# A change to a kernel

A Trainium2 kernel in raw Bass. Each change is traced through the code before it is run; then its result is given, and at the end why.

## The inputs

From the reference program:

~~~python
D_MODEL = 1024
BATCH = 1
SEQ = 512
DEPTH = 1
HEAD_DIM = 64
SCALE = HEAD_DIM ** -0.5
EPS = 1e-6
NEG = -1e30
DIL_PAIRS = ((128, 1), (512, 4), (2048, 16))
N_DIL_GROUPS = len(DIL_PAIRS)
HEADS_A = 8
WIDTH_A = N_DIL_GROUPS * HEADS_A * HEAD_DIM
OUT_A = HEADS_A * HEAD_DIM
ROT_DIM_A = HEAD_DIM // 4
THETA_PARTIAL = 500000.0
HEADS_B_Q = 8
HEADS_B_KV = 2
WIDTH_B_Q = HEADS_B_Q * HEAD_DIM
WIDTH_B_KV = HEADS_B_KV * HEAD_DIM
OUT_B = WIDTH_B_Q
Q_BLOCK = 128
GRID_W = 64
THETA_AXIAL = 10000.0
N_BRANCHES = 2
IN_COLS = 3 * WIDTH_A + WIDTH_B_Q + 2 * WIDTH_B_KV + N_BRANCHES * D_MODEL
N_EXPERTS = 32
TOP_K = 4
D_FF = 1024
SWIGLU_LIMIT = 7.0
SWIGLU_ALPHA = 1.702
EXPERT_BLOCK = 128
DEPTH_2 = 2
CHUNK = 64
NEG_INF = -1e30
N_BRANCH = 3
BR_WIDTH = 512
SGU_BLOCK = 128
SGU_GROUPS = 8
SGU_GROUP_DIM = BR_WIDTH // SGU_GROUPS
MLA_HEADS = 8
MLA_NOPE = 64
MLA_ROPE = 32
MLA_V = 64
MLA_QK = MLA_NOPE + MLA_ROPE
MLA_Q_RANK = 256
MLA_KV_RANK = 128
ROPE_BASE = 10000.0
def setup_inputs(seed=0):
    out = dict(first_inputs(seed))
    for name, value in second_inputs(seed + 1).items():
        if name != "x":
            out[name + "_2"] = value
    return out
def setup_inputs(seed=0):
    import zlib
    import numpy as np
    out = dict(_drawn_inputs(seed))
    spreads = {}
    factors = {'b_gate': 6.055,
     'kn_a': 4.745,
     'qn_b': 3.036,
     'b_gate_up': 3.193,
     'b_down': 3.562,
     'sgu_ln_b_2': 5.314,
     'mla_q_norm_g_2': 5.081,
     'mla_kv_norm_g_2': 3.425}
    for name, (base, spread) in spreads.items():
        noise = np.random.default_rng([zlib.crc32(name.encode()), seed]).standard_normal(out[name].shape)
        drawn = base * np.exp(spread * noise) if base else spread * noise
        out[name] = __import__('jax').numpy.asarray(drawn.astype(out[name].dtype))
    for name, factor in factors.items():
        out[name] = (out[name] * factor).astype(out[name].dtype)
    return out
~~~

## The kernel

This version passes the check below. Parts that the changes do not touch are left out, as marked.

~~~python
from contextlib import ExitStack
import numpy as np
import concourse.bass as bass
from concourse import mybir
P = 128
S = 512
TT = S // P
D = 1024
E = 64
EPS = 1e-6
NEG = -1e30
ATT_SCALE = E ** -0.5
DILATIONS = ((128, 1), (512, 4), (2048, 16))
GRID_W = 64
NE, TOPK = 32, 4
# ... lines 16 to 18 left out
MLA_SCALE = 96 ** -0.5
# ... lines 20 to 26 left out
def rope_tables(dim, theta, pos):
    half = dim // 2
    inv = (theta ** (-(np.arange(half, dtype=np.float32) / np.float32(half)))).astype(np.float32)
    ang = pos.astype(np.float32)[:, None] * inv[None, :]
    c, s = np.cos(ang).astype(np.float32), np.sin(ang).astype(np.float32)
# ... lines 32 to 60 stand in the diff
        ("ident", np.eye(P)), ("ropeA_c", tiled(ca)), ("ropeA_s", tiled(sa)),
        ("ropeB_c", tiled(np.concatenate([rc, cc], 1))), ("ropeB_s", tiled(np.concatenate([rs, cs], 1))),
# ... lines 63 to 71 left out
class At(dict):
    def of(self, name):
        return self.get(name, 0)
    def step(self, by, times=1):
        for k, v in by.items():
            self[k] = self.of(k) + times * v
    def inside(self, i, by):
        c = At(self)
        for k, v in by.items():
            c[k] = self.of(k) + i * v
        return c
def build(nc, A, out):
    ctx = ExitStack()
    with ctx:
        consts = constant_parts()
        AR = ctx.enter_context(nc.sbuf_tensor("arena", [P, 53200], F32))
        PS = ctx.enter_context(nc.psum_tensor("banks", [P, 8, 512], F32))
# ... lines 89 to 91 left out
        X, HT, W, CON = 0, 4096, 8192, 12288
        off = CON
        CO = {}
        for n, a in consts:
            CO[n] = off
            off += a.shape[1]
        NCONST = off - CON
# ... lines 99 to 105 stand in the diff
        SC = off
        PTS = SC + 3072
# ... lines 108 to 119 stand in the diff
            return AR[p0:p0 + p, o:o + a * b].rearrange("p (a b) -> p a b", a=a)
        def v3(o, a, b, c, p=P, p0=0):
            return AR[p0:p0 + p, o:o + a * b * c].rearrange("p (a b c) -> p a b c", a=a, b=b)
        def dyn(o, n, p=P, p0=0):
            return AR[p0:p0 + p, bass.ds(o, n)]
        ident = v(CO["ident"], P)
        x3 = v2(X, TT, D)
        hT = v2(HT, 8, S)
# ... lines 128 to 134 stand in the diff
                 "y_rdy rsc_rdy tok_rdy scattered bdown_in comb0 comb1 comb2 comb3 fin_mm x_out "
                 "ws_in ws_rdy sgu_mm sgu_in ln_sd lat_ms lat_sd lat_rdy "
                 "bias_rows0 bias_rows1 seen post_ms post_sd "
                 "pe_done act_done dve_done pool_done").split()
        SEM = {n: ctx.enter_context(nc.semaphore(n)) for n in names}
# ... lines 140 to 143 left out
        def up(count):
            return count + BASE
        def apart(eng, count):
            if not isinstance(count, int):
                eng.sem_inc(SEM["seen"])
        V, AC, G, PE = nc.vector, nc.scalar, nc.gpsimd, nc.tensor
# ... lines 150 to 157 left out
        def sp_after(sp, c):
            for other in ("pe", "act", "dve", "pool"):
                sp.wait_ge(SEM[other + "_done"], c.of("fence"))
                apart(sp, c.of("fence"))
# ... lines 162 to 192 left out
        def tr_pe(pe, c, k, ins):
# ... lines 194 to 196 left out
            for q, a in enumerate(ins):
# ... lines 198 to 200 left out
                last = PE.transpose(PS[0:m, 4 + k % 4, q * P:q * P + a.shape[0]], a, ident)
            last.then_inc(SEM["tr"], 1)
        def tr_out(eng, who, c, k, dst, cnt, m=P):
# ... lines 204 to 209 stand in the diff
                V.tensor_copy(dst, src).then_inc(SEM["tr_free"], 1)
        def dense_sp(sp, c, k, src):
            T = c.of("T") + k
            for h in range(2):
                for dst, s_ in [src(h)]:
                    if h == 0:
                        sp.wait_ge(SEM["w0_free"], up(T))
# ... lines 217 to 221 left out
        def dense_pe(pe, c, k, lhsT, kt, ncols, before=None, moving=None):
            T = c.of("T") + k
            for h in range(2):
                pe.wait_ge(SEM["w0_in" if h == 0 else "w1_in"], 16 * T + 16)
                apart(pe, 16 * T + 16)
                for tt in range(TT):
# ... lines 228 to 236 left out
                    else:
                        for q in range(kt // 2):
                            kk = h * (kt // 2) + q
                            if moving:
                                last = PE.matmul(PS[:, tt], Wh[h][:, q, tt * P:(tt + 1) * P], moving(kk),
                                                 start=(kk == 0), stop=(kk == kt - 1))
                            else:
                                last = PE.matmul(PS[:, tt, 0:ncols], lhsT(kk, tt), Wh[h][:, q, 0:ncols],
                                                 start=(kk == 0), stop=(kk == kt - 1))
                    if h == 1:
                        last.then_inc(SEM["mm"], 1)
                if h == 0:
                    last.then_inc(SEM["w0_free"], 1)
        def unit(c, k, tt):
            return 4 * (c.of("T") + k) + tt + 1
# ... lines 252 to 258 stand in the diff
            def sp_(sp, c):
                sp_after(sp, c)
                sp.dma_start(v(GROW, D), gain(c).partition_broadcast(P)).then_inc(SEM["grow_in"], 16)
# ... lines 262 to 265 left out
            def act_(act, c):
# ... lines 267 to 269 left out
                for tt in range(TT):
                    if tt + 1 < TT:
                        square(tt + 1)
                    act.wait_ge(SEM["norm_ms"], up(c.of("norm_ms") + tt + 1))
                    apart(act, c.of("norm_ms") + tt + 1)
# ... lines 275 to 281 stand in the diff
                    apart(dve, c.of("norm_sq") + tt + 1)
                    m = ss[:, tt:tt + 1]
                    V.tensor_scalar(m, m, 1.0 / D, EPS, ALU.mult, ALU.add).then_inc(SEM["norm_ms"], 1)
# ... lines 285 to 296 left out
            def pe_(pe, c):
                for tt in range(TT):
                    pe.wait_ge(SEM["norm_h"], up(c.of("norm_h") + tt + 1))
                    apart(pe, c.of("norm_h") + tt + 1)
                    for q in range(2):
                        tr_pe(pe, c, 2 * tt + q, [hb[:, tt, (4 * q + a) * P:(4 * q + a + 1) * P] for a in range(4)])
# ... lines 303 to 306 left out
        def rotate(dst, src, tc, ts, nh, nb, half, paired=False):
# ... lines 308 to 364 left out
                    V.tensor_tensor(st, st, cfg["gain"](c, k).unsqueeze(1).to_broadcast([P, nh, E]), ALU.mult)
# ... lines 366 to 372 left out
        QKT, VA, QBT, KBT, VB, OA, OB = (BIG + o for o in (0, 12288, 18432, 20480, 20992, 21504, 23552))
# ... lines 374 to 384 left out
                "gain": lambda c, k: dyn(GAINS + (c.of("tile") + k) * E, E)}
# ... lines 386 to 393 left out
        QKC = {"tr": 4, "T": 1, "qk_ms": 4, "qk_sd": 4, "qk_ready": 4, "tile": 1}
        def constants():
            def sp_(sp, c):
                sp.dma_start(x3, A["x"].rearrange("b (t p) d -> p (b t) d", p=P)).then_inc(SEM["const_in"], 16)
                sp.dma_start(v(CON, NCONST), A["consts"]).then_inc(SEM["const_in"], 16)
                sp.dma_start(v(GAINS, 512), A["qk_gains"].partition_broadcast(P)).then_inc(SEM["const_in"], 16)
                sp.dma_start(v(RVAL, 16).bitcast(I32), A["assignment"]).then_inc(SEM["mask_in"], 16)
                sp.dma_start(v(MASKA, MW // 2).bitcast(BF16), A["masks"]).then_inc(SEM["mask_in"], 16)
# ... lines 402 to 404 left out
        def project_first():
# ... lines 406 to 423 left out
            def sp_(sp, c):
                for i in range(0, 6):
                    dense_sp(sp, c.inside(i, QKC), 0, lambda h: rows(w_in, 8, h, i * 512, 512))
                dense_sp(sp, c, 6, lambda h: rows(w_in, 8, h, 4608, 512))
                dense_sp(sp, c, 7, lambda h: rows(w_in, 8, h, 5120, 256))
# ... lines 429 to 436 left out
            def v_act(act, c):
                for i in range(0, 3):
                    ci = c.inside(i, {"T": 1})
                    for tt in range(TT):
                        act.wait_ge(SEM["mm"], up(unit(ci, 0, tt)))
                        apart(act, unit(ci, 0, tt))
                        AC.activation(dyn(VA + tt * 1536 + i * 512, 512), PS[:, tt], ACT.Copy).then_inc(SEM["ev"], 1)
            def v_dve(dve, c):
# ... lines 445 to 672 stand in the diff
                    for tt in range(TT):
                        for q in range(F // 4):
# ... lines 675 to 680 stand in the diff
            def dve_(dve, c):
                for k, tt, q, src, dst in units():
# ... lines 683 to 695 stand in the diff
            base = B + 4096 + (2048 if nbr == 3 else 0)
            PJ = base + 8192
            GS = PJ + 2048
            KC = {"T": 2 * nbr, "sig": 4 * nbr}
            def sp_(sp, c0):
# ... lines 701 to 728 left out
            def dve_(dve, c0):
# ... lines 730 to 733 left out
                for n in range(0, 2):
                    c = c0.inside(n, KC)
                    for b in range(nbr):
# ... lines 737 to 742 left out
                        def apply(tt):
# ... lines 744 to 751 left out
                            V.tensor_tensor(m, m, g, ALU.add).then_inc(SEM["applied"], 1)
# ... lines 753 to 756 left out
                        apply(TT - 1)
# ... lines 758 to 764 stand in the diff
                    dense_sp(sp, c0.inside(n, {"T": 1}), 0, lambda h: rows(w_out(c0), 8, h, n * 512, 512))
            def pe_(pe, c0):
                for n in range(0, 2):
                    dense_pe(pe, c0.inside(n, {"T": 1}), 0, lambda kk, tt: mT[:, kk, tt * P:(tt + 1) * P], 8, 512)
            return sp_, pe_
        def out_stage(mT, w_out):
            sp_, pe_ = out_products(mT, w_out)
            def dve_(dve, c0):
# ... lines 773 to 781 left out
        GATES, GT, BT = R + 2560, R + 2624, R + 3200
        WR = BIG + 8192
        TAB = QST
        BE, BOFF, NBLK, FEW = SM + 64, SM + 128, SM + 192, SM + 256
        def router_stage():
# ... lines 787 to 789 left out
            M = v2(R + 768, TT, NE)
# ... lines 791 to 824 left out
            def act_(act, c):
                act.wait_ge(SEM["top_rdy"], up(1))
                AC.activation(e4, e4, ACT.Exp).then_inc(SEM["top_exp"], 1)
                act.wait_ge(SEM["logit_mm"], up(2))
                AC.activation(v(GT, S, NE), PS[0:NE, 3], ACT.Copy)
            def dve_(dve, c):
# ... lines 831 to 873 left out
                J = MAXBLK + 1
# ... lines 875 to 1007 left out
                def copy_T(n):
                    act.wait_ge(SEM["xt"], up(n))
                    apart(act, n)
                    AC.activation(v(XT, D), PS[:, 4:6].rearrange("p a b -> p (a b)"), ACT.Copy).then_inc(SEM["xt_free"], 1)
# ... lines 1012 to 1098 left out
        def combine_stage():
            BD = W
# ... lines 1101 to 1124 left out
                        V.drain()
            return Stage({}, sp=sp_, pe=pe_, dve=dve_)
# ... lines 1127 to 1133 stand in the diff
        def wl(name):
            return lambda c: A[name][bass.ds(c.of("layer"), 1)].rearrange("o a b -> (o a) b")
        w2 = wl("w_in_2")
        def dense_hT(k0, cols, across=()):
            def sp_(sp, c):
                for k, (c0, n) in enumerate(cols):
                    dense_sp(sp, c, k0 + k, lambda h: rows(w2(c), 8, h, c0, n))
            def pe_(pe, c):
                for k, (c0, n) in enumerate(cols):
                    dense_pe(pe, c, k0 + k, lambda kk, tt: hT[:, kk, tt * P:(tt + 1) * P], 8, n,
                             moving=(lambda kk: hT[:, kk]) if k in across else None)
# ... lines 1145 to 1228 left out
        QM, KV, DN, CQT, CKVT, LROW, MQT, MKT = (LB + o for o in (0, 3072, 8192, 9856, 10880, 11392, 11776, 15872))
        def latent_stages():
# ... lines 1231 to 1233 left out
            def sp_(sp, c):
                sp_after(sp, c)
                sp.dma_start(v(LROW, 384), A["mla_norms"][bass.ds(c.of("layer"), 1)].rearrange("o w -> (o w)").partition_broadcast(P)).then_inc(
                    SEM["bdown_in"], 16)
                sp0(sp, c)
# ... lines 1239 to 1339 left out
            def copy3(who, par):
                def run(eng, c):
                    for k, tt, hq, src, dst in heads():
                        if k % 2 == par:
                            eng.wait_ge(SEM["tr_free"], up(c.of("tr") + k))
                            apart(eng, c.of("tr") + k)
                            tr_out(eng, who, c, k, v2(dst, 8, S, 96)[:, 4 * hq:4 * hq + 4, tt * P:(tt + 1) * P], 4, 96)
                return run
# ... lines 1348 to 1363 stand in the diff
            sp0, pe_ = dense_hT(0, [(c0s, 512), (c0s + 512, 512), (c0s + 1024, 512), (c0s + 1536, 512)],
                                across=(0, 1, 3))
            def sp_(sp, c):
                sp_after(sp, c)
                sp0(sp, c)
            def act_(act, c):
                for k in range(4):
                    for tt in range(TT):
# ... lines 1372 to 1376 left out
                        else:
                            AC.activation(v(SC + 512 * tt, 512), PS[:, tt], ACT.Copy)
                            AC.activation(v(YC + 512 * tt, 512), PS[:, tt], ACT.Sigmoid).then_inc(SEM["ev"], 1)
            def dve_(dve, c):
                dve.wait_ge(SEM["ev"], up(unit(c, 3, 3)))
                apart(dve, unit(c, 3, 3))
                V.tensor_tensor(v(YC, 2048), v(YC, 2048), v(SC, 2048), ALU.mult)
# ... lines 1384 to 1415 stand in the diff
            sq = v(SM + 8, 8)
            yo = v2(YO, TT, D)
            def sp_(sp, c):
                sp_after(sp, c)
                sp.dma_start(v(GROW, D), A["post_g_2"][bass.ds(c.of("layer"), 1)].rearrange("o w -> (o w)").partition_broadcast(P)).then_inc(
                    SEM["grow_in"], 16)
                products_sp(sp, c)
            def act_(act, c):
# ... lines 1424 to 1455 left out
        dilated, grouped = attention_first()
        merge_1, turn_merged_1, mT = merge_stage(
# ... lines 1458 to 1460 left out
        norm_ffn = norm_stage(lambda c: A["norm_ffn_g"], BIG, want_h2=True)
# ... lines 1462 to 1468 stand in the diff
        YT = [v2(LB, 4, S), v2(YB, 4, S), v2(YC, 4, S)]
# ... lines 1470 to 1645 left out
def lay_out(inputs):
    f = {k: np.ascontiguousarray(a) for k, a in inputs.items()}
    cat = np.concatenate
# ... lines 1649 to 1654 stand in the diff
    m["qk_gains"] = cat([f["qn_a"].reshape(-1), f["kn_a"].reshape(-1), f["qn_b"], f["kn_b"]])
    m["b_gate_up_T"] = f["b_gate_up"].reshape(NE, 16, P).transpose(2, 0, 1).reshape(P, NE * 16)
# ... lines 1657 to 1660 left out
    r, cc = np.arange(P)[:, None], np.arange(256)[None, :]
# ... lines 1662 to 1673 left out
    A = {k: nc.dram_tensor(f"in_{k}", a.shape, mybir.dt.from_np(a.dtype), kind="ExternalInput").ap() for k, a in m.items()}
# ... lines 1675 to 1678 left out
~~~

## The check

Each version is built for the chip and then run in the instruction-level simulator with its race detector on. The run must end, and the outputs must be finite and agree with the reference within bounds. A version can fail by a data race, a semaphore race, a deadlock, NaN or inf, wrong values, a read of memory that it has not written, or a refusal by the build. The simulator fills memory that was never written with NaN and refuses most reads of bytes that still belong to an earlier tile.

## Change 1, to the kernel above

~~~diff
--- before.py
+++ after.py
@@ -32,29 +32,24 @@
     return np.concatenate([c, c], 1), np.concatenate([-s, s], 1)
 def tiled(a):
     return a.reshape(TT, P, -1).transpose(1, 0, 2).reshape(P, -1)
+def residue_order():
+    return np.arange(S).reshape(P, 4).T.reshape(-1)
+WIDE = S + 2 * P
 def window_masks():
-    t = np.arange(S)
-    ok = []
-    for window, dil in DILATIONS:
-        d = t[None, :] - t[:, None]
-        ok.append((d % dil == 0) & (np.abs(d) <= (window // (2 * dil)) * dil))
+    t = residue_order()
+    d = t[None, :] - t[:, None]
+    ok = [(d % dil == 0) & (np.abs(d) <= (window // (2 * dil)) * dil) for window, dil in DILATIONS]
     cols = []
     for i in range(TT):
         r = slice(i * P, (i + 1) * P)
-        lo, hi = near(i)
-        cols.append(np.concatenate([ok[2][r], ok[1][r], ok[0][r, lo * P:hi * P]], 1))
+        cols.append(np.concatenate([ok[0][r], ok[1][r, r], ok[2][r, r]], 1))
     return np.where(np.concatenate(cols, 1), 0.0, NEG).astype(np.float32)
-def near(i):
-    return max(0, i - 1), min(TT, i + 2)
-def width_a(i):
-    lo, hi = near(i)
-    return 2 * S + (hi - lo) * P
 def constant_parts():
-    t = np.arange(S)
+    t, o = np.arange(S), residue_order()
     r = np.arange(P)
-    ca, sa = rope_tables(16, 500000.0, t)
-    rc, rs = rope_tables(32, 10000.0, t // GRID_W)
-    cc, cs = rope_tables(32, 10000.0, t % GRID_W)
+    ca, sa = rope_tables(16, 500000.0, o)
+    rc, rs = rope_tables(32, 10000.0, o // GRID_W)
+    cc, cs = rope_tables(32, 10000.0, o % GRID_W)
     cm, sm = rope_tables(32, 10000.0, t)
     chunk = np.where((r[None, :] // 64) <= (r[:, None] // 64), 0.0, NEG)
     parts = [
@@ -99,7 +94,7 @@
         GAINS = off
         off += 512
         MASKA = off
-        MW = sum(width_a(i) for i in range(TT))
+        MW = TT * WIDE
         off += MW // 2
         RVAL = off
         off += 16
@@ -108,12 +103,8 @@
         QST = PTS + 1536
         SM = QST + 1536
         GROW = SM + 1024
-        KST = GROW
         BIG = GROW + 1536
         LB = BIG + 6144
-        VST = [SM + 256, SM + 512]
-        VST3 = [SM + 256, BIG + 25600]
-        assert VST3[1] + 768 <= 53200, (BIG, LB)
         def v(o, n, p=P, p0=0):
             return AR[p0:p0 + p, o:o + n]
         def v2(o, a, b, p=P, p0=0):
@@ -128,7 +119,7 @@
         Wh = [v2(W, 4, 512), v2(W + 2048, 4, 512)]
         names = ("const_in mask_in grow_in norm_sq norm_ms norm_sd norm_h tr tr_free "
                  "w0_in w1_in w0_free mm ev qk_ms qk_sd qk_ready "
-                 "staged qk sm p_rdy normed v_staged pt_rdy pt_free pv o_done "
+                 "biased qk sm p_rdy normed pt_rdy pt_free pv o_done "
                  "gb_in sig_in sig_out applied "
                  "h2_out logit_mm top_rdy top_exp sel_rdy pos_mm addr_rdy list_in listed gathered gmat_rdy table_rdy "
                  "slot_in ch0 ch1 ch2 ch3 ch4 ch5 ch_free rows_in xt xt_free act_g sig_g act_rdy rows_out "
@@ -204,6 +195,8 @@
             eng.wait_ge(SEM["tr"], up(c.of("tr") + k + 1))
             apart(eng, c.of("tr") + k + 1)
             src = PS[0:m, 4 + k % 4, 0:cnt * P].rearrange("p (a t) -> p a t", a=cnt)
+            if len(dst.shape) == 4:
+                src = src.rearrange("p a (u r) -> p a r u", r=4)
             if who == "act":
                 AC.activation(dst, src, ACT.Copy).then_inc(SEM["tr_free"], 1)
             else:
@@ -252,7 +245,9 @@
         def rows(ap2d, kt, h, c0, ncols):
             src = ap2d.rearrange("(k p) n -> p k n", p=P)[:, h * (kt // 2):(h + 1) * (kt // 2), bass.ds(c0, ncols)]
             return Wh[h][:, 0:kt // 2, 0:ncols], src
-        def norm_stage(gain, HB, want_h2=False):
+        def in_order(dst, tt):
+            return dst.rearrange("p a (u r) -> p a r u", r=4)[:, :, tt]
+        def norm_stage(gain, HB, want_h2=False, natural=False):
             ss = v(SM, 4)
             sd = v(SM + 4, 4)
             hb = v2(HB, TT, D)
@@ -275,7 +270,8 @@
                     AC.activation(sd[:, tt:tt + 1], ss[:, tt:tt + 1], ACT.Sqrt).then_inc(SEM["norm_sd"], 1)
                 for tt in range(TT):
                     for q in range(2):
-                        tr_out(act, "act", c, 2 * tt + q, hT[:, 4 * q:4 * q + 4, tt * P:(tt + 1) * P], 4)
+                        h4 = hT[:, 4 * q:4 * q + 4]
+                        tr_out(act, "act", c, 2 * tt + q, in_order(h4, tt) if natural else h4[:, :, tt * P:(tt + 1) * P], 4)
             def dve_(dve, c):
                 def mean(tt):
                     dve.wait_ge(SEM["norm_sq"], up(c.of("norm_sq") + tt + 1))
@@ -445,228 +441,144 @@
                 dve.wait_ge(SEM["mask_in"], 32)
             return heads, Stage({"T": 3}, sp=v_sp, pe=v_pe, act=v_act, dve=v_dve)
         def attention(a):
-            Gn, npairs, wide = a["groups"], a["pairs"], a.get("wide")
-            KC = {"u": 8, "g": 8 * Gn, "staged": 2, "bias": 1 if a.get("sp") else 0}
-            def prob(x):
-                return (SC, SC + 1536, W, W + 2048)[x % 4] if wide else SC + 512 * (x % 4)
-            ahead = 0 if wide else 1
-            def bank(x):
-                return ahead * (x % 2)
-            banks = 3 if wide else 2
-            def turned(x, gi):
-                return (3, 4, 7)[gi] if wide else 3 + x % 2
-            def turn_at(x):
-                return PTS if wide else PTS + 512 * (x % 2)
-            def negmax(x):
-                return v(SM + 128 + x % 4, 1)
-            def rowsum(x):
-                return v(SM + 132 + x % 4, 1)
-            def pairs(eng, c0, first, body):
-                first(c0)
-                for p in range(0, npairs - 1):
-                    body(c0.inside(p, KC), p, False)
-                c = At(c0)
-                c.step(KC, npairs - 1)
-                body(c, npairs - 1, True)
-            def place(p, x):
-                return p + x // 8, x % 8 // TT, x % TT
-            def pe_(pe, c0):
-                def QK(c, p, x):
-                    pp, s, i = place(p, x)
+            wide = a.get("wide")
+            units = 4 * TT
+            room = WIDE if wide else S
+            tiles_of = [a["W"](i) // P for i in range(TT)]
+            groups_of = [-(-2 * nt // 4) for nt in tiles_of]
+            first_group = [sum(groups_of[x % TT] for x in range(u)) for u in range(units + 1)]
+            KC = {"u": units, "g": first_group[units], "pairs": 4, "biased": 4 if a.get("sp") else 0}
+            def prob(u, s):
+                return SC + room * (2 * (u % 3) + s)
+            def turn_at(u):
+                return W + 2 * room * (u % 2)
+            def score_bank(u, s):
+                return 2 * s if wide else 2 * (u % 2) + s
+            def stat(o, u, s, n=1):
+                return v(SM + 128 + 8 * o + 2 * (u % 4) + s, n)
+            def pe_(pe, c):
+                def scores(u):
+                    p, i = u // TT, u % TT
+                    pe.wait_ge(SEM["sm"], up(c.of("u") + (u if wide else u - 1)))
+                    for seg in zip(a["scores"](p, 0, i), a["scores"](p, 1, i)):
+                        for s in range(2):
+                            lhsT, rhs, o, n = seg[s]
+                            last = PE.matmul(PS[:, score_bank(u, s) + o // 512, o % 512:o % 512 + n], lhsT, rhs,
+                                             start=True, stop=True)
+                    last.then_inc(SEM["qk"], 1)
+                def turn(u):
+                    nt = tiles_of[u % TT]
+                    pe.wait_ge(SEM["normed"], up(c.of("u") + u + 1))
+                    for k in range(groups_of[u % TT]):
+                        g = first_group[u] + k
+                        pe.wait_ge(SEM["pt_free"], up(c.of("g") + g - 1))
+                        for q in range(4 * k, min(2 * nt, 4 * k + 4)):
+                            last = PE.transpose(PS[:, 4 + (c.of("g") + g) % 2, (q % 4) * P:(q % 4 + 1) * P],
+                                                v(prob(u, q // nt) + (q % nt) * P, P), ident)
+                        last.then_inc(SEM["pt_rdy"], 1)
+                def values(u):
+                    p, i = u // TT, u % TT
+                    nt = tiles_of[i]
                     if i == 0:
-                        pe.wait_ge(SEM["staged"], up(c.of("staged") + x // 4 + 1))
-                        apart(pe, c.of("staged"))
-                    pe.wait_ge(SEM["sm"], up(c.of("u") + x - ahead))
-                    apart(pe, c.of("u"))
-                    for lhsT, rhs, o, n in a["scores"](pp, s, i):
-                        last = PE.matmul(PS[:, bank(x) + o // 512, o % 512:o % 512 + n], lhsT, rhs, start=True, stop=True)
-                    last.then_inc(SEM["qk"], 1)
-                def T(c, x):
-                    u, g = c.of("u"), c.of("g")
-                    nt = a["W"](x % TT) // P
-                    pe.wait_ge(SEM["normed"], up(u + x + 1))
-                    apart(pe, u)
-                    for gi in range(Gn):
-                        pe.wait_ge(SEM["pt_free"], up(g + x * Gn + gi + 1 - banks))
-                        apart(pe, g)
-                        for q in range(gi * 4, min(nt, gi * 4 + 4)):
-                            last = PE.transpose(PS[:, turned(x, gi), (q % 4) * P:(q % 4 + 1) * P],
-                                                v(prob(x) + q * P, P), ident)
-                        last.then_inc(SEM["pt_rdy"], 1)
-                def body(c, p, final):
-                    u, g = c.of("u"), c.of("g")
-                    for x in range(8):
-                        _, s, i = place(p, x)
-                        nt = a["W"](i) // P
-                        if x + 3 < 8 or not final:
-                            QK(c, p, x + 3)
-                        if x + 1 < 8 or not final:
-                            T(c, x + 1)
-                        if i == 0:
-                            pe.wait_ge(SEM["o_done"], up(c.of("staged") + s - 1))
-                            apart(pe, u)
-                            pe.wait_ge(SEM["v_staged"], up(c.of("staged") + s + 1))
-                            apart(pe, u)
-                        tiles = a["tiles"](i)
-                        for q in range(nt):
-                            if q % 4 == 0:
-                                pe.wait_ge(SEM["pt_free"], up(g + x * Gn + q // 4 + 1))
-                                apart(pe, g)
-                            last = PE.matmul(PS[E * s:E * (s + 1), 5 + s, i * P:(i + 1) * P],
-                                             v((VST3 if wide else VST)[s] + tiles[q] * E, E), v(turn_at(x) + q * P, P),
-                                             start=(q == 0), stop=(q == nt - 1))
-                        last.then_inc(SEM["pv"], 1)
-                def first(c):
-                    for x in range(3):
-                        QK(c, 0, x)
-                    T(c, 0)
-                pairs(pe, c0, first, body)
-            def act_(act, c0):
-                def exp(c, p, x):
-                    w = a["W"](x % TT)
-                    act.wait_ge(SEM["sm"], up(c.of("u") + x + 1))
-                    apart(act, c.of("u"))
-                    sc = v(prob(x), w)
-                    AC.activation(sc, sc, ACT.Exp, bias=negmax(x), scale=a["scale"],
-                                  accum_out=rowsum(x)).then_inc(SEM["p_rdy"], 1)
-                def copy_T(c, x):
-                    u, g = c.of("u"), c.of("g")
-                    w = a["W"](x % TT)
-                    for gi in range(Gn):
-                        n = min(w - gi * 512, 512)
-                        act.wait_ge(SEM["pt_rdy"], up(g + x * Gn + gi + 1))
-                        apart(act, g)
-                        if gi == 0:
-                            act.wait_ge(SEM["pv"], up(u + x - ahead))
-                            apart(act, u)
-                        AC.activation(v(turn_at(x) + gi * 512, n), PS[:, turned(x, gi), 0:n], ACT.Copy).then_inc(
+                        pe.wait_ge(SEM["o_done"], up(c.of("pairs") + p - 1))
+                    pe.wait_ge(SEM["pt_free"], up(c.of("g") + first_group[u + 1]))
+                    for q in range(nt):
+                        for s in range(2):
+                            last = PE.matmul(PS[E * s:E * (s + 1), 6 + p % 2, i * P:(i + 1) * P], a["value"](p, s, i, q),
+                                             v(turn_at(u) + (s * nt + q) * P, P), start=(q == 0), stop=(q == nt - 1))
+                    last.then_inc(SEM["pv"], 1)
+                scores(0)
+                scores(1)
+                for u in range(units):
+                    if u + 2 < units:
+                        scores(u + 2)
+                    turn(u)
+                    if u:
+                        values(u - 1)
+                values(units - 1)
+            def act_(act, c):
+                def exp(u):
+                    act.wait_ge(SEM["sm"], up(c.of("u") + u + 1))
+                    for s in range(2):
+                        sc = v(prob(u, s), a["W"](u % TT))
+                        AC.activation(sc, sc, ACT.Exp, bias=stat(0, u, s), scale=a["scale"],
+                                      accum_out=stat(1, u, s)).then_inc(SEM["p_rdy"], 1)
+                def copy(u):
+                    nt = tiles_of[u % TT]
+                    act.wait_ge(SEM["pv"], up(c.of("u") + u - 1))
+                    for k in range(groups_of[u % TT]):
+                        g = first_group[u] + k
+                        n = min(2 * nt - 4 * k, 4) * P
+                        act.wait_ge(SEM["pt_rdy"], up(c.of("g") + g + 1))
+                        AC.activation(v(turn_at(u) + 512 * k, n), PS[:, 4 + (c.of("g") + g) % 2, 0:n], ACT.Copy).then_inc(
                             SEM["pt_free"], 1)
-                def body(c, p, final):
-                    for x in range(8):
-                        if x + 2 < 8 or not final:
-                            exp(c, p, x + 2)
-                        if x + 1 < 8 or not final:
-                            copy_T(c, x + 1)
-                def first(c):
-                    exp(c, 0, 0)
-                    exp(c, 0, 1)
-                    copy_T(c, 0)
-                pairs(act, c0, first, body)
-            def dve_(dve, c0):
-                def top(c, p, x):
-                    pp, s, i = place(p, x)
+                exp(0)
+                exp(1)
+                for u in range(units):
+                    copy(u)
+                    if u + 2 < units:
+                        exp(u + 2)
+            def dve_(dve, c):
+                def top(u):
+                    p, i = u // TT, u % TT
                     w = a["W"](i)
-                    dve.wait_ge(SEM["qk"], up(c.of("u") + x + 1))
-                    apart(dve, c.of("u"))
-                    dve.wait_ge(SEM["pt_rdy"], up(c.of("g") + Gn * (x - 3)))
-                    apart(dve, c.of("g"))
                     if i == 0 and a.get("sp"):
-                        dve.wait_ge(SEM["staged"], up(c.of("staged") + x // 4 + 1))
-                        apart(dve, c.of("staged"))
-                    m = v(SM + 136 + x % 4, 1)
-                    sc = PS[:, bank(x):bank(x) + 3].rearrange("p a b -> p (a b)")[:, 0:w]
-                    V.tensor_tensor_reduce(out=v(prob(x), w), in0=sc, in1=a["mask"](s, i), scale=1.0,
-                                           scalar=-3e38, op0=ALU.add, op1=ALU.max, accum_out=m)
+                        dve.wait_ge(SEM["biased"], up(c.of("biased") + p + 1))
+                    dve.wait_ge(SEM["pt_rdy"], up(c.of("g") + first_group[max(u - 2, 0)]))
+                    dve.wait_ge(SEM["qk"], up(c.of("u") + u + 1))
+                    for s in range(2):
+                        b = score_bank(u, s)
+                        sc = PS[:, b:b + 2].rearrange("p a b -> p (a b)")[:, 0:w]
+                        V.tensor_tensor_reduce(out=v(prob(u, s), w), in0=sc, in1=a["mask"](p, s, i), scale=1.0,
+                                               scalar=-3e38, op0=ALU.add, op1=ALU.max, accum_out=stat(2, u, s))
                     V.drain()
-                    V.tensor_scalar(negmax(x), m, -a["scale"], None, ALU.mult).then_inc(SEM["sm"], 1)
-                def norm(c, p, x):
-                    dve.wait_ge(SEM["p_rdy"], up(c.of("u") + x + 1))
-                    apart(dve, c.of("u"))
-                    r = v(SM + 140 + x % 4, 1)
-                    V.reciprocal(r, rowsum(x))
-                    V.drain()
-                    pr = v(prob(x), a["W"](x % TT))
-                    V.tensor_scalar(pr, pr, r, None, ALU.mult).then_inc(SEM["normed"], 1)
-                def body(c, p, final):
-                    for x in range(8):
-                        if x + 3 < 8 or not final:
-                            top(c, p, x + 3)
-                        if x + 2 < 8 or not final:
-                            norm(c, p, x + 2)
-                        _, s, i = place(p, x)
-                        if i == TT - 1:
-                            dve.wait_ge(SEM["pv"], up(c.of("u") + x + 1))
-                            apart(dve, c.of("u"))
-                            a["finish"](p, s, PS[E * s:E * (s + 1), 5 + s]).then_inc(SEM["o_done"], 1)
-                def first(c):
-                    for x in range(3):
-                        top(c, 0, x)
-                    norm(c, 0, 0)
-                    norm(c, 0, 1)
-                pairs(dve, c0, first, body)
-            def pool_(pool, c0):
-                def bring(c, p, s):
-                    G.drain()
-                    a["stage"](pool, c, p, s).then_inc(SEM["staged"], 1)
-                def bring_values(c, p, s):
-                    G.drain()
-                    a["values"](p, s).then_inc(SEM["v_staged"], 1)
-                for s in range(2):
-                    bring(c0, 0, s)
-                    bring_values(c0, 0, s)
-                for p in range(0, npairs - 1):
-                    c = c0.inside(p, KC)
+                    V.tensor_scalar(stat(0, u, 0, 2), stat(2, u, 0, 2), -a["scale"], None, ALU.mult).then_inc(SEM["sm"], 1)
+                def norm(u):
+                    w = a["W"](u % TT)
                     for s in range(2):
-                        pool.wait_ge(SEM["sm"], up(c.of("u") + 4 * (s + 1)))
-                        apart(pool, c.of("u"))
-                        bring(c.inside(1, KC), p + 1, s)
-                        pool.wait_ge(SEM["pv"], up(c.of("u") + 4 * (s + 1)))
-                        apart(pool, c.of("u"))
-                        bring_values(c, p + 1, s)
-            def sp_(sp, c0):
-                if a.get("sp"):
-                    sp_after(sp, c0)
-                    a["sp"](sp, c0, 0, 0)
-                    a["sp"](sp, c0, 0, 1)
-                    for p in range(0, npairs - 1):
-                        c = c0.inside(p, KC)
-                        for s in range(2):
-                            sp.wait_ge(SEM["staged"], up(c.of("staged") + s + 1))
-                            apart(sp, c.of("staged"))
-                            a["sp"](sp, c, p + 1, s)
-            return Stage({k: n * npairs for k, n in KC.items()}, pe=pe_, act=act_, dve=dve_, pool=pool_, sp=sp_)
-        def bring_tiles(dst, at, stride):
-            src = dyn(at, TT * stride).rearrange("p (k n) -> p k n", k=TT)[:, :, 0:E]
-            return G.tensor_copy(v2(dst, TT, E), src)
-        def qst(s, g, n, p=E):
-            return v(QST + 512 * g, n, p, E * s)
-        def kst(s, g, n):
-            return v(KST + 512 * g, n, E, E * s)
+                        dve.wait_ge(SEM["p_rdy"], up(2 * (c.of("u") + u) + s + 1))
+                        V.reciprocal(stat(3, u, s), stat(1, u, s))
+                        V.drain()
+                        pr = v(prob(u, s), w)
+                        last = V.tensor_scalar(pr, pr, stat(3, u, s), None, ALU.mult)
+                    last.then_inc(SEM["normed"], 1)
+                def finish(p):
+                    dve.wait_ge(SEM["pv"], up(c.of("u") + TT * (p + 1)))
+                    a["finish"](p, PS[:, 6 + p % 2]).then_inc(SEM["o_done"], 1)
+                top(0)
+                top(1)
+                norm(0)
+                for u in range(units):
+                    if u + 2 < units:
+                        top(u + 2)
+                    if u + 1 < units:
+                        norm(u + 1)
+                    if u % TT == 1 and u > TT:
+                        finish(u // TT - 1)
+                finish(3)
+            return Stage(KC, pe=pe_, act=act_, dve=dve_, pool=a.get("pool"), sp=a.get("sp"))
         def attention_first():
-            def stage_(pool, c, p, s):
-                for g in range(3):
-                    G.tensor_copy(qst(s, g, S), dyn(QKT + (4 * g) * 512 + p * 512, S, E, E * s))
-                    last = G.tensor_copy(kst(s, g, S), dyn(QKT + (12 + 4 * g) * 512 + p * 512, S, E, E * s))
-                return last
+            maskb = v(MASKA, MW // 2).bitcast(BF16)
             def scores(p, s, i):
-                lo, hi = near(i)
-                r = []
-                for g, o, c0, n in ((2, 0, 0, S), (1, S, 0, S), (0, 2 * S, lo * P, (hi - lo) * P)):
-                    r.append((v(QST + 512 * g + i * P, P, E, E * s),
-                              v(KST + 512 * g + c0, n, E, E * s), o, n))
-                return r
-            moff = [sum(width_a(j) for j in range(i)) for i in range(TT)]
-            maskb = v(MASKA, MW // 2).bitcast(BF16)
-            def tiles(i):
-                lo, hi = near(i)
-                return list(range(8)) + [8 + k for k in range(lo, hi)]
-            def values(p, s):
-                for n, g in enumerate((2, 1, 0)):
-                    last = bring_tiles(VST3[s] + n * TT * E, VA + g * 512 + s * E + p * P, 1536)
-                return last
-            dilated = attention({"groups": 3, "wide": True, "pairs": 4, "scale": ATT_SCALE, "W": width_a,
-                                 "stage": stage_, "scores": scores, "values": values, "tiles": tiles,
-                                 "finish": lambda p, s, ps: V.tensor_copy(dyn(OA + p * 512, S, E, E * s), ps),
-                                 "mask": lambda s, i: maskb[:, moff[i]:moff[i] + width_a(i)]})
-            grouped = attention({"groups": 1, "pairs": 4, "scale": ATT_SCALE, "W": lambda i: S,
-                                 "stage": lambda pool, c, p, s: G.tensor_copy(qst(s, 0, S), dyn(QBT + p * 512, S, E, E * s)),
-                                 "scores": lambda p, s, i: [(v(QST + i * P, P, E, E * s), v(KBT, S, E, E * s), 0, S)],
-                                 "values": lambda p, s: G.tensor_copy(v2(VST[s], TT, E), v2(VB, TT, P)[:, :, s * E:s * E + E]),
-                                 "tiles": lambda i: list(range(TT)),
-                                 "finish": lambda p, s, ps: V.tensor_copy(dyn(OB + p * 512, S, E, E * s), ps),
-                                 "mask": lambda s, i: v(CO["zeros"], S)})
+                def q_of(g):
+                    return v(QKT + 4 * g * 512 + p * 512 + i * P, P, E, E * s)
+                def k_of(g, c0, n):
+                    return v(QKT + (12 + 4 * g) * 512 + p * 512 + c0, n, E, E * s)
+                return [(q_of(0), k_of(0, 0, S), 0, S), (q_of(1), k_of(1, i * P, P), S, P),
+                        (q_of(2), k_of(2, i * P, P), S + P, P)]
+            def value(p, s, i, q):
+                g, tile = (0, q) if q < TT else (q - TT + 1, i)
+                return v(VA + tile * 1536 + g * 512 + p * P + s * E, E)
+            dilated = attention({"wide": True, "scale": ATT_SCALE, "W": lambda i: WIDE, "scores": scores, "value": value,
+                                 "finish": lambda p, ps: V.tensor_copy(v(OA + p * 512, S), ps),
+                                 "mask": lambda p, s, i: maskb[:, i * WIDE:(i + 1) * WIDE]})
+            grouped = attention({"scale": ATT_SCALE, "W": lambda i: S,
+                                 "scores": lambda p, s, i: [(v(QBT + p * 512 + i * P, P, E, E * s), v(KBT, S, E, E * s), 0, S)],
+                                 "value": lambda p, s, i, q: v(VB + q * P + s * E, E),
+                                 "finish": lambda p, ps: V.tensor_copy(v(OB + p * 512, S), ps),
+                                 "mask": lambda p, s, i: v(CO["zeros"], S)})
             return dilated, grouped
-        def transpose_stage(items):
+        def transpose_stage(items, residues=False):
             def units():
                 k = 0
                 for src, dst, F in items:
@@ -675,6 +587,11 @@
                             yield k, tt, q, src, dst
                             k += 1
             total = sum(F for _, _, F in items)
+            def place(dst, q, tt):
+                d4 = dst[:, 4 * q:4 * q + 4]
+                if residues:
+                    return d4.rearrange("p a (r u) -> p a r u", r=4)[:, :, :, 32 * tt:32 * tt + 32]
+                return d4[:, :, tt * P:(tt + 1) * P]
             def pe_(pe, c):
                 for k, tt, q, src, dst in units():
                     tr_pe(pe, c, k, [src[:, tt, (4 * q + a) * P:(4 * q + a + 1) * P] for a in range(4)])
@@ -683,13 +600,13 @@
                     if k % 2 == 1:
                         dve.wait_ge(SEM["tr_free"], up(c.of("tr") + k))
                         apart(dve, c.of("tr") + k)
-                        tr_out(dve, "dve", c, k, dst[:, 4 * q:4 * q + 4, tt * P:(tt + 1) * P], 4)
+                        tr_out(dve, "dve", c, k, place(dst, q, tt), 4)
             def act2(act, c):
                 for k, tt, q, src, dst in units():
                     if k % 2 == 0:
                         act.wait_ge(SEM["tr_free"], up(c.of("tr") + k))
                         apart(act, c.of("tr") + k)
-                        tr_out(act, "act", c, k, dst[:, 4 * q:4 * q + 4, tt * P:(tt + 1) * P], 4)
+                        tr_out(act, "act", c, k, place(dst, q, tt), 4)
             return Stage({"tr": total}, pe=pe_, act=act2, dve=dve_)
         def merge_stage(B, nbr, yT, w_branch, w_gate, gate_bias, gb_at):
             merged = v2(B + 4096 + (2048 if nbr == 3 else 0), TT, D)
@@ -758,7 +675,7 @@
                         V.drain()
             merge = Stage({"T": 4 * nbr, "sig": 8 * nbr, "gb": 1}, sp=sp_, pe=pe_, act=act_, dve=dve_)
             turned = v2(base + 4096, 8, S)
-            return merge, transpose_stage([(merged, turned, 8)]), turned
+            return merge, transpose_stage([(merged, turned, 8)], residues=nbr == 3), turned
         def out_products(mT, w_out):
             def sp_(sp, c0):
                 for n in range(0, 2):
@@ -1127,7 +1044,7 @@
         def output_stage():
             def sp_(sp, c):
                 sp_after(sp, c)
-                sp.dma_start(out.rearrange("b (t p) d -> p (b t) d", p=P), x3).then_inc(SEM["x_out"], 16)
+                sp.dma_start(out.rearrange("b (u r) d -> u (b r) d", r=4), x3).then_inc(SEM["x_out"], 16)
                 sp.wait_ge(SEM["x_out"], 16)
             return Stage({}, sp=sp_)
         YA, YB, YC = BIG, BIG + 2048, BIG + 4096
@@ -1348,16 +1265,15 @@
             turned = Stage({"tr": 16}, pe=pe3, act=copy3("act", 0), dve=copy3("dve", 1))
             def W_(i):
                 return P * (i + 1)
-            def finish(p, s, ps):
-                o = dyn(YB + p * 512, S, E, E * s)
+            def finish(p, ps):
+                o = v(YB + p * 512, S)
                 return V.tensor_tensor(o, ps, o, ALU.mult)
-            return latents, raised, turned, attention({"groups": 1, "pairs": 4, "scale": MLA_SCALE, "W": W_,
-                       "stage": lambda pool, c, p, s: G.tensor_copy(v(QST + 512 * s, S, 96), dyn(MQT + s * 512 + p * 1024, S, 96)),
-                       "scores": lambda p, s, i: [(v(QST + 512 * s + i * P, P, 96), dyn(MKT + s * 512 + p * 1024, W_(i), 96), 0, W_(i))],
-                       "values": lambda p, s: bring_tiles(VST[s], KV + s * 160 + 96 + p * 320, 1280),
-                       "tiles": lambda i: list(range(i + 1)),
-                       "finish": finish,
-                       "mask": lambda s, i: v(CO["chunk_mask"] + S - W_(i), W_(i))})
+            return latents, raised, turned, attention({
+                "scale": MLA_SCALE, "W": W_, "finish": finish,
+                "scores": lambda p, s, i: [(v(MQT + s * 512 + p * 1024 + i * P, P, 96),
+                                            v(MKT + s * 512 + p * 1024, W_(i), 96), 0, W_(i))],
+                "value": lambda p, s, i, q: v(KV + q * 1280 + p * 320 + s * 160 + 96, E),
+                "mask": lambda p, s, i: v(CO["chunk_mask"] + S - W_(i), W_(i))})
         CQK, CV = LB, LB + 4096
         def chunk_stages():
             c0s = 1952 + 512
@@ -1384,32 +1300,40 @@
             heads = Stage({"T": 4}, sp=sp_, pe=pe_, act=act_, dve=dve_)
             def W_(i):
                 return P * (i + 1)
-            BH = QST + 512
             def raw(s):
-                return v(SC + 2048 + 256 * s, 256)
-            def stage_(pool, c, p, s):
-                pool.wait_ge(SEM[f"bias_rows{s}"], 16 * c.of("bias") + 16)
-                apart(pool, 16 * c.of("bias") + 16)
-                b = BH + 512 * s
-                G.tensor_scalar(v(b + 256, 256), raw(s), 1.0 / ATT_SCALE, None, ALU.mult)
-                G.tensor_scalar(v(b, 256), raw(s)[:, 0:1].to_broadcast([P, 256]), 1.0 / ATT_SCALE, None, ALU.mult)
-                G.drain()
-                G.memset(v(b + 448, 64, 64), NEG)
-                G.drain()
-                G.tensor_copy(kst(s, 0, S), dyn(CQK + 2048 + p * 512, S, E, E * s))
-                return G.tensor_copy(qst(s, 0, S), dyn(CQK + p * 512, S, E, E * s))
-            def spb(sp, c, p, s):
-                src = A["rel_rows"][bass.ds(c.of("layer") * 8 + 2 * p + s, 1)].rearrange("o p w -> (o p) w")
-                sp.dma_start(raw(s), src).then_inc(SEM[f"bias_rows{s}"], 16)
-            def finish(p, s, ps):
-                o = dyn(YC + p * 512, S, E, E * s)
+                return v(SC + 5120 + 256 * s, 256)
+            def bias_at(p, s):
+                return SC + 3072 + 1024 * (p % 2) + 512 * s
+            def biases(pool, c0):
+                for p in range(4):
+                    if p > 1:
+                        pool.wait_ge(SEM["sm"], up(c0.of("u") + 4 * (p - 1)))
+                    for s in range(2):
+                        pool.wait_ge(SEM[f"bias_rows{s}"], 16 * (c0.of("biased") + p) + 16)
+                        b = bias_at(p, s)
+                        G.tensor_scalar(v(b + 256, 256), raw(s), 1.0 / ATT_SCALE, None, ALU.mult)
+                        G.tensor_scalar(v(b, 256), raw(s)[:, 0:1].to_broadcast([P, 256]), 1.0 / ATT_SCALE, None, ALU.mult)
+                    G.drain()
+                    for s in range(2):
+                        G.memset(v(bias_at(p, s) + 448, 64, 64), NEG)
+                    G.drain().then_inc(SEM["biased"], 1)
+            def rows_of(sp, c0):
+                sp_after(sp, c0)
+                for p in range(4):
+                    if p:
+                        sp.wait_ge(SEM["biased"], up(c0.of("biased") + p))
+                    for s in range(2):
+                        src = A["rel_rows"][c0.of("layer") * 8 + 2 * p + s]
+                        sp.dma_start(raw(s), src).then_inc(SEM[f"bias_rows{s}"], 16)
+            def finish(p, ps):
+                o = v(YC + p * 512, S)
                 return V.tensor_tensor(o, ps, o, ALU.mult)
-            return heads, attention({"groups": 1, "pairs": 4, "scale": ATT_SCALE, "W": W_, "stage": stage_, "sp": spb,
-                       "scores": lambda p, s, i: [(v(QST + i * P, P, E, E * s), kst(s, 0, W_(i)), 0, W_(i))],
-                       "values": lambda p, s: bring_tiles(VST[s], CV + s * E + p * P, 512),
-                       "tiles": lambda i: list(range(i + 1)),
-                       "finish": finish,
-                       "mask": lambda s, i: v(BH + 512 * s + S - W_(i), W_(i))})
+            return heads, attention({
+                "scale": ATT_SCALE, "W": W_, "finish": finish, "pool": biases, "sp": rows_of,
+                "scores": lambda p, s, i: [(v(CQK + p * 512 + i * P, P, E, E * s),
+                                            v(CQK + 2048 + p * 512, W_(i), E, E * s), 0, W_(i))],
+                "value": lambda p, s, i, q: v(CV + q * 512 + p * P + s * E, E),
+                "mask": lambda p, s, i: v(bias_at(p, s) + S - W_(i), W_(i))})
         def out_post_stage(mT, w_out, YO):
             products_sp, pe_ = out_products(mT, w_out)
             st = v(SM, 4)
@@ -1462,7 +1386,7 @@
         route = router_stage()
         experts = expert_stage()
         combine = combine_stage()
-        norm_pre = norm_stage(lambda c: A["pre_g_2"][bass.ds(c.of("layer"), 1)].rearrange("o w -> (o w)"), LB)
+        norm_pre = norm_stage(lambda c: A["pre_g_2"][bass.ds(c.of("layer"), 1)].rearrange("o w -> (o w)"), LB, natural=True)
         gating = sgu_stage()
         latents, raised, turn_latent, latent_attention = latent_stages()
         heads_2, chunk_attention = chunk_stages()
@@ -1649,6 +1573,7 @@
     m = {k: f[k] for k in ("x", "norm_mix_g", "w_in", "w_proj_a", "w_proj_b", "w_out", "norm_ffn_g", "w_router",
                            "b_router", "w_gate_up", "w_down", "b_down", "w_in_2", "pre_g_2", "post_g_2",
                            "mla_w_uq_2", "mla_w_ukv_2", "w_branch_2", "w_out_2")}
+    m["x"] = f["x"][:, residue_order()]
     m["w_proj_b"] = f["w_proj_b"].reshape(2, 4, E, D).transpose(1, 0, 2, 3).reshape(S, D)
     m["b_gate"] = f["b_gate"].reshape(-1)
     m["gate_b_2"] = f["gate_b_2"].reshape(2, -1)
~~~

### Trace

1. Hunks in order.
 - Host tables: `residue_order` and `WIDE` = 512 + 256 = 768 added; masks and the three first-layer rope tables reordered; `near` and `width_a` gone.
 - `MW = TT * WIDE`; `KST`, `VST`, `VST3` gone.
 - Semaphores `staged` and `v_staged` gone, `biased` added.
 - `tr_out`: 4-D destinations. `norm_stage`: `natural`, a stride-4 write of `hT`.
 - `attention` rewritten: banks 0-3 scores, 4/5 transposes, 6/7 values; `SC`, `W` and `SM+128..159` in SBUF; all semaphores from `qk` to `o_done`.
 - `transpose_stage` and `merge_stage`: `residues`. `output_stage`: DRAM view. Latent and chunk attention: direct operands; chunk adds a Pool bias stage. `norm_pre` is natural; `m["x"]` permuted.

2. Order of tokens. `np.arange(S).reshape(P, 4).T.reshape(-1)` puts token 4u+r at position 128r+u. The load gives partition u, tile r the token 4u+r. The store view `"b (u r) d -> u (b r) d"` puts it back in row 4u+r, so values are right. The `(b r)` group has b of size 1 with stride 512·D beside r with stride D. Old `(b t)` had mergeable strides (4·128·D = 512·D). Whether `rearrange` accepts this for a size-1 axis cannot be seen; a risk stays.

3. Masks. Dilation 4 allows |d| ≤ 256 with equal residue mod 4; dilation 16 needs equality mod 16, which implies mod 4. Both lie inside tile i, so `ok[1][r, r]` and `ok[2][r, r]` lose nothing. Columns are 512 + 128 + 128 = 768. `scores` uses offsets 0, S, S+P: bank offset 0 (512 wide), then bank 1 at 0 and 128. `value` maps q=0..3 to group 0, q=4 to group 1 tile i, q=5 to group 2 tile i. The orders agree. `MW` falls from 5376 to 3072, so space shrinks.

4. Layer-two order. In `norm_stage`, `in_order(h4, tt)` selects columns 4u+tt, and the source's t is u: token 4u+tt lands at column 4u+tt. `place` with residues gives [P, 4, 4, 32]; source token 128tt+4u'+r goes to 128r+32tt+u', the right position. The patterns have one partition dim and three free dims, within the 4-D form the Trainium skill (SBUF page) gives for an operand. Does the gate see the same order as the branches? Both come from natural `hT`, and only the merged turn is reordered, so `x3` is added in residue order. `cm, sm` keep `t`. First-layer merge has nbr 2, no residues, and all of its stream is in residue order. The grouped attention has a zero mask and reordered axial rope, so permutation does not matter.

5. SBUF map. Wide `prob` spans SC to SC+6·768 = SC+4608; narrow spans 3072. `bias_at` covers SC+3072..5120, `raw` SC+5120..5632, and SM starts at SC+6144. `turn_at` takes 2·1536 = 3072 of W's 4096 columns when wide, 2048 when narrow. Stat columns: 4·8 = 32 from SM+128. No overlap inside a stage.

6. W is also the weight buffer, and narrow attention did not use it before. Can SP prefetch the next stage's weights over it? After the latent attention, the chunk heads begin `sp_after(sp, c)` before `sp0`. After grouped and chunk comes presumably `merge_stage`, whose `sp_` lines are left out, as is the stage list. The wide attention in the passing code already put probabilities at `W, W + 2048` and `dense_sp` itself waits `w0_free` for h == 0, which completed projections satisfy. That points to a fence in the merge, but does not show it.

7. Score banks. Wide: `scores(u)` waits `sm` ≥ u, so unit u-1 has left banks 0-3. Narrow: `sm` ≥ u-1, so unit u-2 has left its pair. `sm` rises on the `tensor_scalar` behind `V.drain()`, after both PSUM reads. Heads s=0 and s=1 use row tiles 0 and 64 but write different banks, so the TensorE row-tile collision does not arise.

8. Prob and transpose slots. `top(3)` waits `pt_rdy` ≥ `first_group[1]` = 3: unit 0 fully transposed out of slot 0. Middle, `top(9)`: `first_group[7]`, units 0-6. Group counts: wide 3 per unit, total 48; causal 1, 1, 2, 2, total 24 by stage. Turn group g waits `pt_free` ≥ g-1, so the previous user g-2 of bank 4+g%2 is copied. `copy(2)` waits `pv` ≥ 1: `values(0)` is done with that W half. `values(u)` waits `first_group[u+1]` copies. Each closes.

9. Deadlock by hand, wide. PE: scores 0, scores 1 (`sm`≥1, top 0), scores 2 (`sm`≥2, top 1), turn 0 (norm 0, which needs exp 0). ACT: exp 0, exp 1, copy 0, exp 2 (top 2, which needs `qk`≥3, issued before turn 0). PE next: scores 3 (`sm`≥3), turn 1 (norm 1), values 0, then scores 4 (top 3, needing turn 0). Turn 2's third group needs copies of unit 2, and copy 2 needs values 0, already issued. Last trips: values 14 follow turn 15, then values 15, and `finish(3)` waits `pv` ≥ 16. No cycle.

10. Value bank. Pair p uses bank 6+p%2. `finish(0)` at DVE u=5 waits `pv` ≥ 4 while PE writes bank 7; `values(8)` waits `o_done` ≥ 1. Do the two interleaved `start` flags erase one another? Outputs are partitions 0-63 and 64-127. The Trainium skill on PSUM says a first matmul clears the bank's bits only in the quadrants written, and groups in different quadrants are independent. Closed.

11. Statistics. `p_rdy` rises twice per unit, matched by `2 * (c.of("u") + u) + s + 1`. Stat slots repeat after four units; `top(u+4)` follows norm(u) on DVE, which waited for both exps. In `norm` a drain separates reciprocal from use, and the second head's drain precedes the counted scale.

12. Chunk biases. Pool p=0: `bias_rows` 16; p=2 waits `sm` ≥ 4, units 0-3 done with slot 0. SP loads pair 1 after `biased` ≥ 1. `memset` follows a drain over the `tensor_scalar`; the last drain carries the increment, a form the Trainium skill (PSUM page) names as a valid barrier. Layer two starts at `biased`=4, rows wait 80 = 5·16. `biased` relies on the hidden `BASE` treatment, as does every `up` count; in `attention` the lowest thresholds are -1 against the old -9.

13. Plain indices such as `A["rel_rows"][c0.of("layer") * 8 + 2 * p + s]` and the dropped `apart` calls assume integer counts. Lines setting the layer loop are left out. Latent operands sit at partition 0 with 96 rows, values at q·1280 + 320p + 160s + 96, the old addresses.

14. Forecast. No printed line yields a fault. The riskiest new access is the narrow attention's write into W; for the latent case `sp_after` in the chunk heads closes it, and for the merge the line is unseen. The store view and integer layer are smaller risks. A pass is the likeliest result, with a race on W or a build refusal behind it.

Verdict before the run: it passes the check (chance of passing: 73 in 100).

### Result

The version passed the check. It also gave the right result on a Trainium2 chip.

## Why change 1 passed

A near version was refused by the build:

~~~text
AssertionError: matmul: the stationary operand (lhsT) lowers to [[53200, 128], [4, 4], [16, 32]], which must be a [K, M] pattern with exactly one free dimension (got 3 dims including the partition dim); slice or rearrange lhsT so its free dims merge (the compiler back end: "RHS AP can only have one free dimension")
  line 1470, in _: out_2.pe(pe, cl)
  line 168, in pe: self.of_pe(pe, c)
  line 685, in pe_: dense_pe(pe, c0.inside(n, {"T": 1}), 0, tokens, 8, 512)
  line 238, in dense_pe: last = PE.matmul(PS[:, tt, 0:ncols], lhsT(kk, tt), Wh[h][:, q, 0:ncols],
~~~

From that version to this one (the hunks that bear on the fault; 2 others are left out):

~~~diff
--- before.py
+++ after.py
@@ -34,6 +34,5 @@
     return a.reshape(TT, P, -1).transpose(1, 0, 2).reshape(P, -1)
 def residue_order():
-    r, c, i = np.arange(4)[:, None, None], np.arange(4)[None, :, None], np.arange(32)[None, None, :]
-    return (16 * i + 4 * c + r).reshape(-1)
+    return np.arange(S).reshape(P, 4).T.reshape(-1)
 WIDE = S + 2 * P
 def window_masks():
@@ -198,5 +197,5 @@
             src = PS[0:m, 4 + k % 4, 0:cnt * P].rearrange("p (a t) -> p a t", a=cnt)
             if len(dst.shape) == 4:
-                src = src.rearrange("p a (c i) -> p a c i", c=dst.shape[2])
+                src = src.rearrange("p a (u r) -> p a r u", r=4)
             if who == "act":
                 AC.activation(dst, src, ACT.Copy).then_inc(SEM["tr_free"], 1)
@@ -580,5 +579,5 @@
                                  "mask": lambda p, s, i: v(CO["zeros"], S)})
             return dilated, grouped
-        def transpose_stage(items):
+        def transpose_stage(items, residues=False):
             def units():
                 k = 0
@@ -589,4 +588,9 @@
                             k += 1
             total = sum(F for _, _, F in items)
+            def place(dst, q, tt):
+                d4 = dst[:, 4 * q:4 * q + 4]
+                if residues:
+                    return d4.rearrange("p a (r u) -> p a r u", r=4)[:, :, :, 32 * tt:32 * tt + 32]
+                return d4[:, :, tt * P:(tt + 1) * P]
             def pe_(pe, c):
                 for k, tt, q, src, dst in units():
@@ -597,5 +601,5 @@
                         dve.wait_ge(SEM["tr_free"], up(c.of("tr") + k))
                         apart(dve, c.of("tr") + k)
-                        tr_out(dve, "dve", c, k, dst[:, 4 * q:4 * q + 4, tt * P:(tt + 1) * P], 4)
+                        tr_out(dve, "dve", c, k, place(dst, q, tt), 4)
             def act2(act, c):
                 for k, tt, q, src, dst in units():
@@ -603,5 +607,5 @@
                         act.wait_ge(SEM["tr_free"], up(c.of("tr") + k))
                         apart(act, c.of("tr") + k)
-                        tr_out(act, "act", c, k, dst[:, 4 * q:4 * q + 4, tt * P:(tt + 1) * P], 4)
+                        tr_out(act, "act", c, k, place(dst, q, tt), 4)
             return Stage({"tr": total}, pe=pe_, act=act2, dve=dve_)
         def merge_stage(B, nbr, yT, w_branch, w_gate, gate_bias, gb_at):
@@ -672,10 +676,6 @@
             merge = Stage({"T": 4 * nbr, "sig": 8 * nbr, "gb": 1}, sp=sp_, pe=pe_, act=act_, dve=dve_)
             turned = v2(base + 4096, 8, S)
-            return merge, transpose_stage([(merged, turned, 8)]), turned
-        def out_products(mT, w_out, residues=False):
-            def tokens(kk, tt):
-                if residues:
-                    return mT[:, kk].rearrange("p (i c r) -> p r c i", c=4, r=4)[:, tt]
-                return mT[:, kk, tt * P:(tt + 1) * P]
+            return merge, transpose_stage([(merged, turned, 8)], residues=nbr == 3), turned
+        def out_products(mT, w_out):
             def sp_(sp, c0):
                 for n in range(0, 2):
@@ -683,5 +683,5 @@
             def pe_(pe, c0):
                 for n in range(0, 2):
-                    dense_pe(pe, c0.inside(n, {"T": 1}), 0, tokens, 8, 512)
+                    dense_pe(pe, c0.inside(n, {"T": 1}), 0, lambda kk, tt: mT[:, kk, tt * P:(tt + 1) * P], 8, 512)
             return sp_, pe_
         def out_stage(mT, w_out):
@@ -1338,5 +1336,5 @@
                 "mask": lambda p, s, i: v(bias_at(p, s) + S - W_(i), W_(i))})
         def out_post_stage(mT, w_out, YO):
-            products_sp, pe_ = out_products(mT, w_out, residues=True)
+            products_sp, pe_ = out_products(mT, w_out)
             st = v(SM, 4)
             sq = v(SM + 8, 8)
~~~

The place where the change could most easily break is the return from natural token order to residue order in the second layer. The residual `x3` stays in residue order, so the merged branches must reach the output product in that order.

The passing version reorders while evacuating the transposes: `place` gives `d4.rearrange("p a (r u) -> p a r u", r=4)[:, :, :, 32 * tt:32 * tt + 32]`, and `tr_out` reads PSUM as `"p a (u r) -> p a r u"`. `out_products` then takes the plain slice `mT[:, kk, tt * P:(tt + 1) * P]`: one free dimension, 128 adjacent columns.

The near version left the merged tile in natural order and reordered in the stationary operand, `mT[:, kk].rearrange("p (i c r) -> p r c i", c=4, r=4)[:, tt]`. Its token order was `16 * i + 4 * c + r`, so for fixed r the free dims were `[4, 4], [16, 32]`. They do not merge, and the build refused at `lhsT(kk, tt)` in `dense_pe`.

The deciding rule, exactly one free dimension for lhsT, comes from the message. A copy by VectorE or ScalarE may carry three free dims, as here. By arithmetic, the new order's strided slice would be `[4, 128]`, one free dim; that form was not run.

The trace in hindsight. The forecast was right. Step 4 decided it: it proved the reordering of the merged turn and the pattern of the copies. It did not check that the stationary operand of the output product keeps one free dimension, the limit the near version met.

Step 7 is false in "Heads s=0 and s=1 use row tiles 0 and 64": latent operands are `v(MQT + ..., P, 96)` and start at partition 0 for both heads; the separate banks still hold.

Step 6 rested on left-out lines for the merge, the stage order and the rest of `dense_sp`, whose waits are printed only in part, steps 12 and 13 on left-out lines for `BASE` and the layer loop. The result settles that the store view builds, the layer index works and no race on W was reported.

To carry over. When a change permutes the token order, write out the steps and counts of each matmul's stationary operand and check that its free dims merge into one; do a reordering that does not merge in the copy that evacuates the transpose.
